# A change to a kernel

A Trainium2 kernel in raw Bass. Each change is traced through the code before it is run; then its result is given, and at the end why.

## The inputs

From the reference program:

~~~python
D_MODEL = 1024
BATCH = 1
SEQ = 1024
DEPTH = 2
GRID_W = 64
CTX_LEN = 256
N_GROUPS = 4
GROUP_W = D_MODEL // N_GROUPS
MIX_W = N_GROUPS * GROUP_W
N_H = 4
HEAD_DIM = GROUP_W // N_H
ROT_DIM = HEAD_DIM // 2
ROPE_THETA = 10000.0
Q_BLOCK = 128
DIFF_QK = HEAD_DIM // 2
MLA_Q_RANK = D_MODEL // 4
MLA_KV_RANK = D_MODEL // 8
MLA_NOPE = HEAD_DIM
MLA_ROPE = ROT_DIM
GLA_DK = HEAD_DIM // 2
GLA_GATE_RANK = 16
GLA_GATE_NORM = 16.0
RET_DK = HEAD_DIM // 2
CHUNK = 64
FFN_HIDDEN = -(-8 * D_MODEL // (3 * 256)) * 256
RMS_EPS = 1e-6
IN_SIZES = (
    N_H * 2 * DIFF_QK, N_H * 2 * DIFF_QK, N_H * HEAD_DIM,
    MLA_Q_RANK, MLA_KV_RANK, MLA_ROPE,
    N_H * GLA_DK, N_H * GLA_DK, N_H * HEAD_DIM, N_H * HEAD_DIM,
    GLA_GATE_RANK, GLA_GATE_RANK,
    N_H * RET_DK, N_H * RET_DK, N_H * HEAD_DIM, N_H * HEAD_DIM,
)
IN_WIDTH = sum(IN_SIZES)
IN_SPLITS = tuple(int(s) for s in np.cumsum(IN_SIZES)[:-1])
kernel_name = 'hybrid_parallel_group_dit_trunk'
def setup_inputs(seed: int = 0) -> dict:
    key = jax.random.key(seed)
    ks = jax.random.split(key, 22)
    def nrm(k, shape, s):
        return jax.random.normal(k, shape, jnp.float32) * s
    eps = 2.0 ** (-5.0 - np.arange(N_H))
    ret_logit = jnp.asarray(np.log((1.0 - eps) / eps).astype(np.float32))
    return {
        'x': nrm(ks[0], (BATCH, SEQ, D_MODEL), 1.0),
        'c': nrm(ks[1], (BATCH, D_MODEL), 1.0),
        'ctx': nrm(ks[2], (BATCH, CTX_LEN, D_MODEL), 1.0),
        'c_ctx': nrm(ks[3], (D_MODEL,), 1.0),
        'ada_w': nrm(ks[4], (DEPTH, D_MODEL, 6 * D_MODEL), 0.5 * D_MODEL ** -0.5),
        'ada_b': nrm(ks[5], (DEPTH, 6 * D_MODEL), 0.02),
        'norm_g': 1.0 + nrm(ks[6], (DEPTH, 4, D_MODEL), 0.02),
        'w_in': nrm(ks[7], (DEPTH, D_MODEL, IN_WIDTH), D_MODEL ** -0.5),
        'diff_lam': nrm(ks[8], (DEPTH, 4, DIFF_QK), 0.1),
        'diff_norm': 1.0 + nrm(ks[9], (DEPTH, HEAD_DIM), 0.02),
        'mla_q_norm': 1.0 + nrm(ks[10], (DEPTH, MLA_Q_RANK), 0.02),
        'mla_kv_norm': 1.0 + nrm(ks[11], (DEPTH, MLA_KV_RANK), 0.02),
        'mla_w_uq': nrm(ks[12], (DEPTH, MLA_Q_RANK, N_H * (MLA_NOPE + MLA_ROPE)), MLA_Q_RANK ** -0.5),
        'mla_w_ukv': nrm(ks[13], (DEPTH, MLA_KV_RANK, N_H * (MLA_NOPE + HEAD_DIM)), MLA_KV_RANK ** -0.5),
        'gla_w_gate': nrm(ks[14], (DEPTH, 2, GLA_GATE_RANK, N_H * GLA_DK), GLA_GATE_RANK ** -0.5),
        'gla_b_gate': nrm(ks[15], (DEPTH, 2, N_H * GLA_DK), 0.1),
        'gla_norm': 1.0 + nrm(ks[16], (DEPTH, HEAD_DIM), 0.02),
        'ret_decay': ret_logit + nrm(ks[17], (DEPTH, 2, N_H), 0.01),
        'ret_norm': 1.0 + nrm(ks[18], (DEPTH, HEAD_DIM), 0.02),
        'w_out': nrm(ks[19], (DEPTH, MIX_W, D_MODEL), MIX_W ** -0.5),
        'ffn_w_in': nrm(ks[20], (DEPTH, D_MODEL, 2 * FFN_HIDDEN), D_MODEL ** -0.5),
        'ffn_w_out': nrm(ks[21], (DEPTH, FFN_HIDDEN, D_MODEL), FFN_HIDDEN ** -0.5),
    }
def setup_inputs(seed=0):
    import zlib
    import numpy as np
    out = dict(_drawn_inputs(seed))
    spreads = {}
    factors = {'diff_lam': 5.914,
     'diff_norm': 8.0,
     'mla_q_norm': 8.0,
     'mla_kv_norm': 8.0,
     'gla_b_gate': 5.286,
     'gla_norm': 8.0,
     'ret_norm': 8.0}
    for name, (base, spread) in spreads.items():
        noise = np.random.default_rng([zlib.crc32(name.encode()), seed]).standard_normal(out[name].shape)
        drawn = base * np.exp(spread * noise) if base else spread * noise
        out[name] = jnp.asarray(drawn.astype(out[name].dtype))
    for name, factor in factors.items():
        out[name] = (out[name] * factor).astype(out[name].dtype)
    return out
~~~

## The kernel

This version passes the check below. Parts that the changes do not touch are left out, as marked.

~~~python
from contextlib import ExitStack
import concourse.bass as bass
from concourse import mybir
F32 = mybir.dt.float32
F32R = mybir.dt.float32r
ALU = mybir.AluOpType
ACT = mybir.ActivationFunctionType
AX = mybir.AxisListType
P = 128
BANK = 512
D = 1024
KD = D // P
CTX, LAT = 256, 1024
N = CTX + LAT
NT = N // P
CT = CTX // P
DEPTH = 2
NH = 4
HD = 64
DK = 32
# ... lines 21 to 26 left out
HID = 2816
KH = HID // P
EPS = 1e-6
GATE_NORM = 16.0
# ... lines 31 to 34 left out
IN_W = 0
# ... lines 36 to 38 left out
IN_CHUNKS = 8
IN_C = IN_W // IN_CHUNKS
ADA_FIRST = 2 * KD
# ... lines 42 to 46 left out
R_H = 0
R_A = KD * N
# ... lines 49 to 54 left out
R_GZ = R_VD + NT * 256
R_B = R_GZ + 2 * N
ARENA = 50048
H_LO, H_HI = R_H, R_A
MIX_LO, MIX_HI = R_H, ARENA - KD * N
FFN_T = BANK
# ... lines 61 to 67 left out
def build(nc, t):
    ctx = ExitStack()
    with ctx:
        def sb(name, shape):
            return ctx.enter_context(nc.sbuf_tensor(name, shape, F32))
        made = {}
        def sem(name):
            if name not in made:
                made[name] = ctx.enter_context(nc.semaphore(name))
            return made[name]
# ... lines 78 to 80 left out
        xdram = nc.dram_tensor("xdram", [P, KD, N], F32).ap()
# ... lines 82 to 84 left out
        def region(start, *dims, parts=P, dtype=F32):
            size = 1
            for d in dims:
                size *= d
            assert start + size <= ARENA
            key = (start, size, dtype is F32R)
            if key not in placed:
                name = f"{'part' if dtype is F32R else 'region'}_{start}_{size}"
                placed[key] = nc.alloc_sbuf_tensor_at(name, [P, size], dtype, offset=arena_at + 4 * start)
            a = placed[key][0:parts, :]
            if len(dims) == 2:
                a = a.rearrange("p (a b) -> p a b", a=dims[0])
            if len(dims) == 3:
                a = a.rearrange("p (a b c) -> p a b c", a=dims[0], b=dims[1])
            if len(dims) == 4:
                a = a.rearrange("p (a b c d) -> p a b c d", a=dims[0], b=dims[1], c=dims[2])
            return a
        def region_r(start, *dims):
            return region(start, *dims, dtype=F32R)
        psum = ctx.enter_context(nc.psum_tensor("psum", [P, 8 * BANK], F32))
        def bank(b, n=BANK, parts=P):
            return psum[0:parts, b * BANK:b * BANK + n]
        ident = sb("ident", [P, P])
        ones = sb("ones", [P, P])
        eps = sb("eps", [P, 1])
# ... lines 110 to 121 left out
        mods_v = mods[:].rearrange("p (l w k s) -> p l w k s", l=DEPTH, w=6, k=KD)
# ... lines 123 to 145 left out
        def handover(who, eng):
            turn[who] += 1
            eng.drain().then_inc(sem("stage_done"), 1)
            eng.wait_ge(sem("stage_done"), 5 * turn[who])
        def first_token(layer, last_part):
# ... lines 151 to 183 stand in the diff
            mixers = l + (j > 0)
# ... lines 185 to 197 stand in the diff
        _at = [R_H + 2 * IN_W]
        def take(*dims, parts=P):
            size = 1
            for d in dims:
                size *= d
# ... lines 203 to 214 left out
        T_SS, T_SR, T_RS, T_RT = (take(NT, 2) for _ in range(4))
# ... lines 216 to 247 left out
        ST_R = take(NT, 2, HD)
        edge = take(2 * P)
        assert _at[0] <= ARENA
        ST_G = region(R_GZ, NC, 2, HD)
# ... lines 252 to 254 left out
        A_PM = [take(N) for _ in range(2)]
        A_PD = [take(N) for _ in range(2)]
        A_PW = take(N)
# ... lines 258 to 278 left out
        def att_tiles(count, eng, slot):
            def tile(i, first):
                for m in range(SLOTS):
                    def half(j):
# ... lines 283 to 304 left out
        class Att:
            def __init__(self, first, count, base, nk, steps):
                self.first, self.count, self.base, self.nk = first, count, base, nk
                self.pieces = att_pieces(nk)
                self.per = sum(p is not None for p in self.pieces)
                self.steps = steps
# ... lines 311 to 316 left out
            def bank(self, q, p):
                return TURNED + (self.per * q + p) % 2
            def has(self, at):
                return at is not None and self.pieces[at[2]] is not None
        def att_loops(l):
# ... lines 322 to 326 left out
            out.append(Att(CT, NT - CT, NT if l else CT, NT, steps))
            return out
        _at[0] = R_A
        F_HM = [take(D) for _ in range(NT)]
# ... lines 331 to 337 stand in the diff
        PREP_CHUNKS = NT // 2
        FIN_CHUNKS = (7, 3)
        prep_chunk = [ADA_FIRST // ADA_M, ADA_FIRST // ADA_M + PREP_CHUNKS + FIN_CHUNKS[0]]
# ... lines 341 to 357 left out
        FREE = {
            "pe": dict(in_made1=10, yb_made=2, gate_made=1,
                       up_made=1),
            "act": dict(in_kept0=2, yb_kept=2,
                        silu_done=1, proj_out=16),
# ... lines 363 to 368 left out
        block = ctx.enter_context(nc.Block())
        @block.sync
        def _(sp):
# ... lines 372 to 383 left out
            def first_modulation():
                for c in range(ADA_FIRST // ADA_M):
                    sp.dma_start(region(R_H + c * ADA_M * D, ADA_M * D), t["ada_w"][c]).then_inc(sem(f"ada0_in{c}"), 16)
                handover("sp", sp)
            def small(l):
                for dst, src in ((wuq, t["w_uq"][l]), (wukv, t["w_ukv"][l]), (bgate[:], t["b_gate"][l]),
# ... lines 390 to 392 left out
                    sp.dma_start(dst, src).then_inc(sem("small_in"), 16)
                sp.wait_ge(sem("wgate_zero"), l + 1)
                for d in range(2):
                    sp.dma_start(wgate[d * GR:(d + 1) * GR, d, :], t["w_gate"][l, :, d, :]).then_inc(sem("small_in"), 16)
            def load_win(l, u, s):
# ... lines 398 to 419 stand in the diff
                    sp.wait_ge(sem("half_made"), l * NT + n - SLOTS_IN + 1)
                src = t["ada_w"][prep_chunk[l] + n // 2].rearrange("p (k n) -> p k n", k=KD)
                sp.dma_start(P_ADA[n % SLOTS_IN], src[:, :, n % 2 * ADA_HALF:(n % 2 + 1) * ADA_HALF]
# ... lines 423 to 492 left out
            def finish(l):
                sp.dma_start(F_OUTG, t["out_g"][l].partition_broadcast(P)).then_inc(sem("outg_in"), 16)
                first, second = fin_batches(l)
                def load_tile(i):
# ... lines 497 to 500 left out
                    for dst, src in ((F_HM[i][:, 0:512], rows(att)), (F_HM[i][:, 512:1024], rows(scans)),
                                     (F_G[i][:, 0:256], rows(proj)[:, COL["gr"]:COL["gr"] + 256]),
                                     (F_G[i][:, 256:512], rows(proj)[:, COL["rg"]:COL["rg"] + 256])):
                        sp.dma_start(dst, src).then_inc(sem(f"fin_in{i % len(first)}"), 16)
# ... lines 505 to 517 left out
                handover("sp", sp)
            def project_back(l, block=None):
# ... lines 520 to 531 stand in the diff
            def hidden(l, block):
                with sp.Fori(0, KH) as u:
                    for half in range(2):
                        sp.wait_ge(sem(f"wf_ready{half}"), block[0] * KH + u + 1)
                        sp.dma_start(region(WF[half][0], KD * P), t["ffn_in"][l, u, half]
                                     ).then_inc(sem(f"wf_in{half}"), 16)
                handover("sp", sp)
# ... lines 539 to 554 left out
        def _(pe):
            mm = nc.tensor.matmul
            def mm3(out, a, b, start, stop):
                mm(out, a[0], b[0], start=start, stop=False)
                mm(out, a[0], b[1], start=False, stop=False)
                return mm(out, a[1], b[0], start=False, stop=stop)
# ... lines 561 to 570 left out
            def modulation_turn(out, rows, n_m):
                for m in range(n_m):
# ... lines 573 to 578 stand in the diff
                    modulation_rows(bank(c), region(R_H + c * ADA_M * D, KD, BANK)).then_inc(sem("ada0_made"), 1)
                pe.wait_ge(sem("ada0_kept"), ADA_FIRST // ADA_M)
# ... lines 581 to 602 stand in the diff
                with pe.Fori(0, IN_CHUNKS // 2) as u:
                    for s in range(2):
                        w = [region_r(at + s * KD * IN_C, KD, IN_C) for at in (WIN_HI, WIN_LO)]
# ... lines 606 to 853 left out
            def project_back(l, block=None):
                per, kk, src_at, _, w_at, units, chunks, t0, n = back(l, block)
                src = [region_r(at, KD if per == 1 else KH, N if per == 1 else FFN_T) for at in src_at]
                pieces = spans(t0) if per == 1 else [(0, n)]
                first = t0 if per == 1 else 0
                _, hi, lo = unit_slots(w_at, block, kk * P)
                with pe.Fori(0, KD // 2) as u:
                    for s in range(2):
                        for j in range(per):
                            slot = j if per == 2 else s
                            w = [region_r(at, kk, P) for at in (hi[slot], lo[slot])]
                            pe.wait_ge(sem("wb_ready"), units + per * (2 * u + s) + j + 3)
                            if j == 0:
                                pe.wait_ge(sem("yb_kept"), chunks + 2 * u + s + 1)
                            for a, m in pieces:
                                out = psum[:, 3 * s * BANK + a - first:3 * s * BANK + a - first + m]
                                for k in range(kk):
                                    last = mm3(out, [x[:, k, :] for x in w], [x[:, j * kk + k, a:a + m] for x in src],
                                               start=(j == 0 and k == 0), stop=(j == per - 1 and k == kk - 1))
                            last.then_inc(sem("yb_made"), 1)
                handover("pe", pe)
# ... lines 875 to 889 stand in the diff
            for l in range(DEPTH):
                project(l)
# ... lines 892 to 903 left out
        def _(act):
            activation = nc.scalar.activation
            free("act", act)
            act.wait_ge(sem("const_in"), 16 * 7)
# ... lines 908 to 950 stand in the diff
                    act.wait_ge(sem(f"win_in{s}"), 16 * (l * (IN_CHUNKS // 2) + c + 1))
                    nc.scalar.copy(region_r(WIN_HI + s * KD * IN_C, KD * IN_C), region(WIN_LO + s * KD * IN_C, KD * IN_C)
                                   ).then_inc(sem("win_hi"), 1)
                def chunk(u, s, is_last):
# ... lines 955 to 965 left out
                    act.dma_start(proj.rearrange("(t p) (c w) -> p t c w", p=P, w=IN_C)[:, :, 2 * u + s, :],
                                  region(WIN_OUT, NT, IN_C)).then_inc(sem("proj_out"), 16)
# ... lines 968 to 975 left out
            def prepare(l):
# ... lines 977 to 1005 left out
                def keep_products(i):
# ... lines 1007 to 1014 left out
                    root = T_RS[:, i, 1:2]
# ... lines 1016 to 1146 left out
            def attend(l):
                for a in att_loops(l):
# ... lines 1149 to 1159 left out
                    def keep_turned(i, q, p):
# ... lines 1161 to 1164 left out
                        first, end = a.pieces[p]
# ... lines 1166 to 1183 left out
            def finish(l):
                first, second = fin_batches(l)
                def square(i):
                    act.wait_ge(sem(f"fin_in{i % len(first)}"), 64 * (2 * l + i // len(first) + 1))
                    if i >= 2:
                        act.wait_ge(sem("fin_ss"), fin_base[l] + i - 1)
                    activation(F_SQ[i % 2], F_HM[i], ACT.Square).then_inc(sem("fin_sq"), 1)
                def roots(b):
                    i, end = b[0], b[-1] + 1
# ... lines 1193 to 1195 left out
                def gate(i):
# ... lines 1197 to 1226 left out
            def project_back(l, block=None):
                per, kk, _, dst_at, w_at, units, chunks, t0, n = back(l, block)
                raw, hi, _ = unit_slots(w_at, block, kk * P)
                def chunk(c, s, is_first):
                    for j in range(per):
# ... lines 1232 to 1235 left out
                        nc.scalar.copy(region_r(hi[slot], kk * P), region(raw[slot], kk * P)
                                       ).then_inc(sem("wb_hi"), 1)
                    if not is_first:
                        keep(c - 1, 1 - s)
# ... lines 1240 to 1246 stand in the diff
                for s in range(2):
                    chunk(s, s, s == 0)
                with act.Fori(1, KD // 2) as u:
# ... lines 1250 to 1253 left out
            def hidden(l, block):
                index, t0, n = block
                def part(u, half):
                    act.wait_ge(sem(f"wf_in{half}"), 16 * (index * KH + u + 1))
                    act.wait_ge(sem("up_made" if half else "gate_made"), index * KH + u + 1)
                    nc.scalar.copy(region_r(WF[half][1], KD * P), region(WF[half][0], KD * P)
                                   ).then_inc(sem(f"wf_hi{half}"), 1)
                def gate(u):
                    act.wait_ge(sem("gate_made"), index * KH + u + 2)
                    act.wait_ge(sem("up_done"), index * KH + u + 1)
                    activation(region(SILU_AT, n), bank(0, n), ACT.Silu).then_inc(sem("silu_done"), 1)
                def product_part(u):
                    act.wait_ge(sem("up_done"), index * KH + u + 2)
                    nc.scalar.copy(region_r(ACT_HI, KH, FFN_T)[:, u, 0:n], region(ACT_LO, KH, FFN_T)[:, u, 0:n]
                                   ).then_inc(sem("act_hi"), 1)
# ... lines 1269 to 1281 stand in the diff
            for l in range(DEPTH):
                project(l)
# ... lines 1284 to 1295 left out
        def _(dve):
# ... lines 1297 to 1333 left out
            def first_modulation():
# ... lines 1335 to 1342 left out
                keep_modulation(bank(4, 2 * ADA_FIRST), 0, ADA_FIRST)
                dve.drain()
                with_gain(0, 1, 0)
# ... lines 1346 to 1389 stand in the diff
                def part(c, s):
                    dve.wait_ge(sem("win_hi"), l * IN_CHUNKS + c + 1)
                    lo = WIN_LO + s * KD * IN_C
                    rest(region_r(lo, KD * IN_C), region(lo, KD * IN_C), region_r(WIN_HI + s * KD * IN_C, KD * IN_C)
# ... lines 1394 to 1422 left out
            def rotate(out, x, scratch, tok, nh, root=None):
                xc, xs = scratch
                half = DK // 2
# ... lines 1426 to 1636 left out
            def attend(l):
                for a in att_loops(l):
# ... lines 1639 to 1643 left out
                    def join_maps(i, h):
# ... lines 1645 to 1651 left out
                        first, other = A_PD[h % 2][:, 0:a.nk * P], A_PW[:, 0:a.nk * P]
# ... lines 1653 to 1676 left out
            def finish(l):
# ... lines 1678 to 1690 left out
                def scale(i):
# ... lines 1692 to 1712 left out
                first, second = fin_batches(l)
# ... lines 1714 to 1728 left out
                for ll, row, gain in (((0, 2, 1), (0, 4, 2), (0, 5, 3), (1, 1, 0)), ((1, 2, 1), (1, 4, 2), (1, 5, 3)))[l]:
                    with_gain(ll, row, gain)
                handover("dve", dve)
# ... lines 1732 to 1738 stand in the diff
                        dve.wait_ge(sem("wb_hi"), units + per * c + j + 1)
                        rest(region_r(lo[slot], kk * P), region(raw[slot], kk * P), region_r(hi[slot], kk * P)
                             ).then_inc(sem("wb_ready"), 1)
                def add(c):
                    dve.wait_ge(sem("sq_made"), chunks + c + 1)
                    v.tensor_tensor(total, total, new, ALU.add).then_inc(sem("sq_added"), 1)
# ... lines 1745 to 1747 left out
                v.tensor_copy(total, new).then_inc(sem("sq_added"), 1)
# ... lines 1749 to 1754 left out
            def hidden(l, block):
                index, t0, n = block
                def part(u, half):
                    dve.wait_ge(sem(f"wf_hi{half}"), index * KH + u + 1)
                    raw, hi, lo = WF[half]
                    rest(region_r(lo, KD * P), region(raw, KD * P), region_r(hi, KD * P)
                         ).then_inc(sem(f"wf_ready{half}"), 1)
                def product(u):
                    dve.wait_ge(sem("up_made"), index * KH + u + 2)
                    dve.wait_ge(sem("silu_done"), index * KH + u + 2)
                    x = region(ACT_LO, KH, FFN_T)[:, u, 0:n]
                    v.tensor_tensor(x, region(SILU_AT, n), bank(1, n), ALU.mult).then_inc(sem("up_done"), 1)
                    dve.wait_ge(sem("act_hi"), index * KH + u + 1)
# ... lines 1768 to 1778 stand in the diff
            for l in range(DEPTH):
                project(l)
# ... lines 1781 to 1792 left out
        def _(pool):
            def idle():
                handover("pool", pool)
# ... lines 1796 to 1845 left out
            def stage_queries(tok, c):
                for part, at in enumerate((Q_HI, Q_HI, R_QKD)):
                    for j in range(NH):
                        src = region_r(at, 2, NT, P)[j * DK:(j + 1) * DK, c, tok, :]
# ... lines 1850 to 1893 left out
            def prepare(l):
                def rotate(out, x, scratch, tok, nh):
                    xc, xs = scratch
                    half = DK // 2
# ... lines 1898 to 1902 left out
                for i in range(NT):
# ... lines 1904 to 1910 left out
                    rotate(T_RR, x[:, COL["rq"]:COL["rq"] + 8 * DK].rearrange("p (h d) -> p h d", h=8), T_S[2], i, 8)
# ... lines 1912 to 1919 stand in the diff
                prepare(l)
                scan(l)
# ... lines 1922 to 1929 stand in the diff
    tok = np.arange(LAT)
# ... lines 1931 to 1935 left out
    cos[CTX:] = np.tile(np.cos(ang), (1, 2))
    sin[CTX:] = np.tile(np.sin(ang), (1, 2))
# ... lines 1938 to 1946 left out
    at = np.arange(CH, dtype=np.float32)
# ... lines 1948 to 1997 left out
~~~

## The check

Each version is built for the chip and then run in the instruction-level simulator with its race detector on. The run must end, and the outputs must be finite and agree with the reference within bounds. A version can fail by a data race, a semaphore race, a deadlock, NaN or inf, wrong values, a read of memory that it has not written, or a refusal by the build. The simulator fills memory that was never written with NaN and refuses most reads of bytes that still belong to an earlier tile.

## Change 1, to the kernel above

~~~diff
--- before.py
+++ after.py
@@ -151,33 +151,74 @@
             return CTX if last_part and layer == DEPTH - 1 else 0
         def spans(c0):
             return [(c, min(BANK, N - c)) for c in range(c0, N, BANK)]
-        def streams(c0):
-            return ([(1, 0, CTX)] if c0 == 0 else []) + [(0, CTX, N)]
+        def streams(a, b):
+            return [(st, max(a, lo), min(b, hi)) for st, lo, hi in ((1, 0, CTX), (0, CTX, N)) if max(a, lo) < min(b, hi)]
         Y1 = R_A + KD * N
         X_AT = R_A + 2 * KD * N
-        NORMS = [dict(y=None, pre=0, layer=0, c0=0)]
-        for _l in range(DEPTH):
-            NORMS.append(dict(y=Y1, gate=2, gain=1, pre=3, layer=_l, c0=first_token(_l, True)))
-            NORMS.append(dict(y=R_H, gate=5, gain=3, pre=0 if _l < DEPTH - 1 else None, layer=_l,
-                              c0=first_token(_l, True)))
-        for _n in NORMS:
-            _n["pre_layer"] = _n["layer"] + (_n.get("gate") == 5)
-        sq_count, read_count, rs_count = [], [], []
-        _a = _b = _c = 0
-        for _n in NORMS:
-            sq_count.append(_a)
-            read_count.append(_b)
-            rs_count.append(_c)
-            _a += KD * (_n["pre"] is not None)
-            _b += KD * (_n["pre"] is not None) + (_n["y"] is not None)
-            _c += (_n["y"] is not None) + (_n["pre"] is not None)
-        SQ_SUM, SQ_NEW = H_HI, H_HI + N
-        N_SQ, N_TMP, N_RS = X_AT + KD * N, X_AT + (KD + 2) * N, X_AT + (KD + 4) * N
-        WIN_LO, WIN_HI, WIN_OUT = Y1, Y1 + 2 * KD * IN_C, Y1 + 4 * KD * IN_C
-        assert WIN_OUT + NT * IN_C <= R_B
         def blocks(l):
             before = len(spans(0)) if l else 0
             return [(before + j, a, n) for j, (a, n) in enumerate(spans(first_token(l, True)))]
+        class Renewal:
+            def __init__(self, layer, is_ffn, span, has_y, x_at, y_at):
+                self.is_ffn, self.has_y, self.x_at, self.y_at = is_ffn, has_y, x_at, y_at
+                self.a, self.b = span
+                self.n = self.b - self.a
+                self.layer, self.gate = layer, 5 if is_ffn else 2
+                self.pre_layer = layer + is_ffn if has_y else 0
+                self.pre = (0 if is_ffn or not has_y else 3) if self.pre_layer < DEPTH else None
+                self.index = len(RENEWALS)
+                self.grown = sum(r.has_y for r in RENEWALS)
+                self.given = sum(r.pre is not None for r in RENEWALS)
+                self.summed = layer + (len(blocks(0)) if layer else 0) + (1 + sum(
+                    r.is_ffn and r.layer == layer for r in RENEWALS) if is_ffn else 0)
+                RENEWALS.append(self)
+            def x(self, k):
+                return region(self.x_at, KD, N)[:, k, self.a:self.b]
+            def y(self, k):
+                return region(self.y_at, KD, N)[:, k, self.a:self.b]
+            def y_root(self):
+                at = 4 * BANK + (0 if self.is_ffn else self.a - first_token(self.layer, True))
+                return psum[:, at:at + self.n]
+            def x_root(self):
+                at = (7 if self.has_y else 5) * BANK
+                return psum[:, at:at + self.n]
+        RENEWALS = []
+        Renewal(0, False, (0, N), False, X_AT, Y1)
+        for _l in range(DEPTH):
+            for _ffn in (False, True):
+                for _, _a, _n in blocks(_l):
+                    Renewal(_l, _ffn, (_a, _a + _n), True, H_HI if _ffn else R_H, R_H if _ffn else H_HI)
+        def renewals(l, is_ffn):
+            return [r for r in RENEWALS if r.has_y and r.layer == l and r.is_ffn == is_ffn]
+        def alone(i):
+            if i == 0:
+                return RENEWALS[0]
+            return renewals((i - 1) // 2, False)[0] if i % 2 else renewals((i - 1) // 2, True)[-1]
+        class Weave:
+            def __init__(self, r, first, per):
+                units = -(-KD // per)
+                self.r, self.y_rooted = r, first
+                self.grow = {k: first + 1 + k // per for k in range(KD)}
+                self.square = {k: u + 1 for k, u in self.grow.items()}
+                self.x_summed = first + units + 3
+                self.scale = {k: self.x_summed + 1 + k // per for k in range(KD)}
+                self.round = {k: u + 1 for k, u in self.scale.items()}
+                self.rest = {k: u + 2 for k, u in self.scale.items()}
+                assert (self.rest if r.pre is not None else self.square)[KD - 1] < KH
+        def woven(l, block):
+            j = block[0] - blocks(l)[0][0]
+            if j:
+                return [Weave(renewals(l, True)[j - 1], 1, 3 if block[2] == FFN_T else 2)]
+            return [Weave(r, 1 + 9 * i, 3 if r.n == FFN_T else 4) for i, r in enumerate(renewals(l, False)[1:])]
+        def steps_at(when, u):
+            return [k for k in range(KD) if when[k] == u]
+        def sum_totals(r):
+            lone = [alone(i) for i in range(2 * DEPTH + 1)]
+            return sum(q.pre is not None and q not in lone for q in RENEWALS[:r.index])
+        def squares_at(block):
+            return (Y1, Y1 + N) if block is None else (H_HI, H_HI + N)
+        WIN_LO, WIN_HI, WIN_OUT = Y1, Y1 + 2 * KD * IN_C, Y1 + 4 * KD * IN_C
+        assert WIN_OUT + NT * IN_C <= R_B
         def back(l, block=None):
             j = 0 if block is None else block[0] - (len(spans(0)) if l else 0) + 1
             done = l * (len(spans(0)) + 1) + j
@@ -185,13 +226,13 @@
             units = KD * (2 * done - mixers)
             if block is None:
                 c0 = first_token(l, True)
-                return 1, KD, (MIX_HI, MIX_LO), Y1, R_A + 2 * N, units, KD * done, c0, N - c0
+                return 1, KD, (MIX_HI, MIX_LO), H_HI, Y1 + 2 * N, units, KD * done, c0, N - c0
             return 2, KH // 2, (ACT_HI, ACT_LO), R_H, W_AT, units, KD * done, block[1], block[2]
         def unit_slots(w_at, block, size):
-            second = w_at + 5 * size if block is None else H_HI + 2 * N if block[1] + block[2] == N else w_at
+            second = w_at + 5 * size if block is None else w_at
             return [w_at, second], [w_at + (1 + i) * size for i in range(2)], [w_at + (3 + i) * size for i in range(2)]
         assert W_AT + 5 * UNIT <= ARENA
-        assert R_A + 2 * N + 6 * KD * P <= Y1
+        assert Y1 + 2 * N + 6 * KD * P <= MIX_HI
         WF = [[W_AT + (3 * half + i) * KD * P for i in range(3)] for half in range(2)]
         SILU_AT = W_AT + 6 * KD * P
         assert SILU_AT + FFN_T <= ARENA
@@ -331,7 +372,7 @@
         F_G = [take(512) for _ in range(NT)]
         F_SQ, F_OUTG = [take(D) for _ in range(2)], take(D)
         F_SS, F_SR, F_RS, F_RT = (take(NT, 16) for _ in range(4))
-        ADA_ROWS0 = region(R_B, ADA_FIRST * P)
+        ADA_ROWS0 = region(X_AT + KD * N, ADA_FIRST * P)
         F_ADA = [take(KD, BANK) for _ in range(2)]
         F_ROWS = take(BANK)
         assert _at[0] <= MIX_HI
@@ -398,22 +439,10 @@
                 sp.dma_start(region(WIN_LO + s * KD * IN_C, KD * IN_C), t["w_in"][l, 2 * u + s]
                              ).then_inc(sem(f"win_in{s}"), 16)
             def norm(i):
-                n = NORMS[i]
-                c0 = n["c0"]
-                src = t["x"] if i <= 1 else xdram
-                for k in range(KD):
-                    sp.dma_start(region(X_AT, KD, N)[:, k, c0:N], src[:, k, c0:N]).then_inc(sem(f"x_in{k}"), 16)
-                if n["pre"] == 0:
+                r = alone(i)
+                if r.pre == 0:
                     for s in range(2):
-                        load_win(n["pre_layer"], 0, s)
-                if n["y"] is not None:
-                    last = n["pre"] is None
-                    for k in range(KD):
-                        sp.wait_ge(sem("x_new"), (i - 1) * KD + k + 1)
-                        xk = region(X_AT, KD, N)[:, k, c0:N]
-                        dst = t["out"][:, k, :] if last else xdram[:, k, c0:N]
-                        sp.dma_start(dst, xk).then_inc(sem("x_out"), 16)
-                    sp.wait_ge(sem("x_out"), 16 * KD * i)
+                        load_win(r.pre_layer, 0, s)
                 handover("sp", sp)
             def load_half(l, n):
                 if n >= SLOTS_IN:
@@ -520,12 +549,12 @@
                 per, kk, _, _, w_at, units, _, _, _ = back(l, block)
                 w = t["w_out"] if block is None else t["ffn_out"]
                 raw = unit_slots(w_at, block, kk * P)[0]
-                alone = int(raw[0] == raw[1])
+                single = int(raw[0] == raw[1])
                 with sp.Fori(0, KD // 2) as u:
                     for s in range(2):
                         for j in range(per):
                             slot = j if per == 2 else s
-                            sp.wait_ge(sem("wb_ready"), units + per * (2 * u + s) + j + 1 + alone)
+                            sp.wait_ge(sem("wb_ready"), units + per * (2 * u + s) + j + 1 + single)
                             sp.dma_start(region(raw[slot], kk * P), w[l, 2 * u + s, :, j * kk * P:(j + 1) * kk * P]
                                          ).then_inc(sem(f"wb_in{slot}"), 16)
                 handover("sp", sp)
@@ -573,6 +602,7 @@
                     last = mm(out[:, 2 * m:2 * m + 2], rows[:, m * P:(m + 1) * P], sel[:], start=True, stop=True)
                 return last
             def first_modulation():
+                sum_x(RENEWALS[0])
                 pe.wait_ge(sem("sil_ready"), 1)
                 for c in range(ADA_FIRST // ADA_M):
                     pe.wait_ge(sem(f"ada0_in{c}"), 16)
@@ -581,22 +611,26 @@
                 pe.wait_ge(sem("sel_ready"), 1)
                 modulation_turn(bank(4), ADA_ROWS0, ADA_FIRST).then_inc(sem("ada0_turned"), 1)
                 handover("pe", pe)
+            def sum_x(r):
+                for k in range(KD):
+                    pe.wait_ge(sem("sq_ready"), r.given * KD + k + 1)
+                    for c in range(0, r.n, BANK):
+                        w = min(BANK, r.n - c)
+                        last = mm(r.x_root()[:, c:c + w], ones[:], r.y(k)[:, c:c + w], start=(k == 0), stop=(k == KD - 1))
+                last.then_inc(sem("x_summed"), 1)
+            def sum_y(r):
+                a, b = (r.a, r.b) if r.is_ffn else (first_token(r.layer, True), N)
+                total = region(squares_at(r.is_ffn or None)[0], N)
+                for c in range(a, b, BANK):
+                    w = min(BANK, b - c)
+                    last = mm(psum[:, 4 * BANK + c - a:4 * BANK + c - a + w], ones[:], total[:, c:c + w], start=True, stop=True)
+                last.then_inc(sem("y_summed"), 1)
             def norm(i):
-                n = NORMS[i]
-                c0 = n["c0"]
-                if n["y"] is not None:
-                    for c, w in spans(c0):
-                        last = mm(psum[:, c - c0:c - c0 + w], ones[:], region(SQ_SUM, N)[:, c:c + w], start=True, stop=True)
-                    last.then_inc(sem("sq_read"), 1)
-                if n["pre"] is not None:
-                    if n["y"] is not None:
-                        pe.wait_ge(sem("rstd_ready"), rs_count[i] + 1)
-                    for k in range(KD):
-                        pe.wait_ge(sem("sq_ready"), sq_count[i] + k + 1)
-                        for c, w in spans(c0):
-                            last = mm(psum[:, c - c0:c - c0 + w], ones[:], region(N_SQ, 2, N)[:, k % 2, c:c + w],
-                                      start=(k == 0), stop=(k == KD - 1))
-                        last.then_inc(sem("sq_read"), 1)
+                r = alone(i)
+                if r.has_y:
+                    sum_y(r)
+                    if r.pre is not None:
+                        sum_x(r)
                 handover("pe", pe)
             def project(l):
                 h = [region_r(at, KD, N) for at in (H_HI, H_LO)]
@@ -875,15 +909,28 @@
             def hidden(l, block):
                 index, t0, n = block
                 h = [region_r(at, KD, N) for at in (H_HI, H_LO)]
-                with pe.Fori(0, KH) as u:
-                    for half in range(2):
-                        w = [region_r(at, KD, P) for at in WF[half][1:]]
-                        pe.wait_ge(sem(f"wf_ready{half}"), index * KH + u + 2)
-                        pe.wait_ge(sem("up_done" if half else "silu_done"), index * KH + u + 1)
-                        for k in range(KD):
-                            last = mm3(bank(half, n), [x[:, k, :] for x in w], [x[:, k, t0:t0 + n] for x in h],
-                                       start=(k == 0), stop=(k == KD - 1))
-                        last.then_inc(sem("up_made" if half else "gate_made"), 1)
+                def units(start, end):
+                    with pe.Fori(start, end) as u:
+                        for half in range(2):
+                            w = [region_r(at, KD, P) for at in WF[half][1:]]
+                            pe.wait_ge(sem(f"wf_ready{half}"), index * KH + u + 2)
+                            pe.wait_ge(sem("up_done" if half else "silu_done"), index * KH + u + 1)
+                            for k in range(KD):
+                                last = mm3(bank(half, n), [x[:, k, :] for x in w], [x[:, k, t0:t0 + n] for x in h],
+                                           start=(k == 0), stop=(k == KD - 1))
+                            last.then_inc(sem("up_made" if half else "gate_made"), 1)
+                done = 0
+                for w_ in woven(l, block):
+                    r = w_.r
+                    if r.is_ffn:
+                        sum_y(r)
+                    if r.pre is not None:
+                        units(done, w_.x_summed)
+                        done = w_.x_summed
+                        pe.wait_ge(sem("sq_total"), sum_totals(r) + 1)
+                        pe.wait_ge(sem("h_normed"), r.given * KD)
+                        mm(r.x_root(), ones[:], r.y(0), start=True, stop=True).then_inc(sem("x_summed"), 1)
+                units(done, KH)
                 handover("pe", pe)
             first_modulation()
             norm(0)
@@ -908,43 +955,44 @@
             act.wait_ge(sem("const_set"), 1)
             activation(sil[:, 0:2 * KD], sil_in[:], ACT.Silu).then_inc(sem("sil_ready"), 1)
             def first_modulation():
+                for k in range(KD):
+                    square(RENEWALS[0], k)
+                root(RENEWALS[0].x_root(), "x_summed", 0, "x_root")
                 for c in range(ADA_FIRST // ADA_M):
                     act.wait_ge(sem("ada0_made"), c + 1)
                     nc.scalar.copy(ADA_ROWS0[:, c * BANK:(c + 1) * BANK], bank(c)
                                    ).then_inc(sem("ada0_kept"), 1)
                 handover("act", act)
+            def root(r_at, summed, count, name):
+                act.wait_ge(sem(summed), count + 1)
+                activation(r_at, r_at, ACT.Ln, scale=1.0 / D, bias=eps[:, 0:1])
+                act.drain()
+                activation(r_at, r_at, ACT.Exp, scale=-0.5).then_inc(sem(name), 1)
+            def square(r, k):
+                if r.has_y:
+                    act.wait_ge(sem("x_new"), r.grown * KD + k + 1)
+                else:
+                    act.wait_ge(sem(f"x_in{k // 2}"), 16)
+                activation(r.y(k), r.x(k), ACT.Square).then_inc(sem("sq_ready"), 1)
+            def round_h(r, k):
+                act.wait_ge(sem("h_normed"), r.given * KD + k + 1)
+                m = mods_v[:, r.pre_layer]
+                for st, a, b in streams(r.a, r.b):
+                    last = activation(region_r(H_HI, KD, N)[:, k, a:b], region(R_H, KD, N)[:, k, a:b], ACT.Identity,
+                                      bias=m[:, r.pre, k, st:st + 1])
+                last.then_inc(sem("h_made"), 1)
             def norm(i):
-                n = NORMS[i]
-                c0 = n["c0"]
-                reads = read_count[i]
-                passes = [p for p in ("y", "pre") if n[p] is not None]
-                for pas, which in enumerate(passes):
-                    if which == "y":
-                        reads += 1
-                    else:
+                r = alone(i)
+                if r.has_y:
+                    c0 = first_token(r.layer, True)
+                    root(r.y_root() if r.is_ffn else psum[:, 4 * BANK:4 * BANK + N - c0], "y_summed", r.summed, "y_root")
+                if r.pre is not None:
+                    if r.has_y:
                         for k in range(KD):
-                            if n["y"] is None:
-                                act.wait_ge(sem(f"x_in{k}"), 16 * (i + 1))
-                            else:
-                                act.wait_ge(sem("x_new"), (i - 1) * KD + k + 1)
-                            if k >= 2:
-                                act.wait_ge(sem("sq_read"), reads + k - 1)
-                            activation(region(N_SQ, 2, N)[:, k % 2, c0:N], region(X_AT, KD, N)[:, k, c0:N], ACT.Square
-                                       ).then_inc(sem("sq_ready"), 1)
-                        reads += KD
-                    act.wait_ge(sem("sq_read"), reads)
-                    r = region(N_RS + pas * N, N)
-                    activation(r[:, c0:N], psum[:, 0:N - c0], ACT.Ln, scale=1.0 / D, bias=eps[:, 0:1])
-                    act.drain()
-                    activation(r[:, c0:N], r[:, c0:N], ACT.Exp, scale=-0.5).then_inc(sem("rstd_ready"), 1)
-                if n["pre"] is not None:
+                            square(r, k)
+                        root(r.x_root(), "x_summed", r.given, "x_root")
                     for k in range(KD):
-                        act.wait_ge(sem("h_normed"), KD * i + k + 1)
-                        hk, hi = region(R_H, KD, N)[:, k, :], region_r(H_HI, KD, N)[:, k, :]
-                        m = mods_v[:, n["pre_layer"]]
-                        for st, a, b in streams(c0):
-                            last = activation(hi[:, a:b], hk[:, a:b], ACT.Identity, bias=m[:, n["pre"], k, st:st + 1])
-                        last.then_inc(sem("h_made"), 1)
+                        round_h(r, k)
                 handover("act", act)
             def project(l):
                 def part(c, s):
@@ -1240,7 +1288,7 @@
                 def keep(c, s):
                     act.wait_ge(sem("sq_added"), chunks + c + 1)
                     act.wait_ge(sem("yb_made"), units + per * (c + 1) + 2)
-                    activation(region(SQ_NEW, N)[:, t0:t0 + n], psum[:, 3 * s * BANK:3 * s * BANK + n], ACT.Square
+                    activation(region(squares_at(block)[1], N)[:, t0:t0 + n], psum[:, 3 * s * BANK:3 * s * BANK + n], ACT.Square
                                ).then_inc(sem("sq_made"), 1)
                     nc.scalar.copy(region(dst_at, KD, N)[:, c, t0:t0 + n], psum[:, 3 * s * BANK:3 * s * BANK + n]
                                    ).then_inc(sem("yb_kept"), 1)
@@ -1269,13 +1317,27 @@
                 part(0, 0)
                 part(0, 1)
                 activation(silu_warm[:], eps[:], ACT.Silu)
-                with act.Fori(1, KH) as u:
+                def renew(u):
+                    for w in woven(l, block):
+                        r = w.r
+                        if r.is_ffn and w.y_rooted == u:
+                            root(r.y_root(), "y_summed", r.summed, "y_root")
+                        if r.pre is not None:
+                            for k in steps_at(w.square, u):
+                                square(r, k)
+                            if w.x_summed == u:
+                                root(r.x_root(), "x_summed", r.given, "x_root")
+                            for k in steps_at(w.round, u):
+                                round_h(r, k)
+                for u in range(1, KH):
                     part(u, 0)
                     gate(u - 1)
+                    renew(u - 1)
                     part(u, 1)
                     product_part(u - 1)
                 gate(KH - 1)
                 product_part(KH - 1)
+                renew(KH - 1)
                 handover("act", act)
             first_modulation()
             norm(0)
@@ -1346,44 +1408,48 @@
                 handover("dve", dve)
             def rest(lo, x, hi):
                 return v.tensor_tensor(lo, x, hi.bitcast(F32), ALU.subtract)
-            def rest_of_h(i, k, c0):
-                dve.wait_ge(sem("h_made"), KD * i + k + 1)
-                shift = mods_v[:, NORMS[i]["pre_layer"], NORMS[i]["pre"], k]
-                for st, a, b in streams(c0):
+            def grow(r, ks):
+                dve.wait_ge(sem("y_root"), r.summed + 1)
+                for k in ks:
+                    v.tensor_tensor(r.y(k), r.y(k), r.y_root(), ALU.mult)
+                dve.drain()
+                for k in ks:
+                    dve.wait_ge(sem(f"x_in{k // 2}"), 16 * (r.index + 1))
+                    for st, a, b in streams(r.a, r.b):
+                        x = region(r.x_at, KD, N)[:, k, a:b]
+                        last = v.scalar_tensor_tensor(out=x, in0=region(r.y_at, KD, N)[:, k, a:b],
+                                                      scalar=mods_v[:, r.layer, r.gate, k, st:st + 1], in1=x,
+                                                      op0=ALU.mult, op1=ALU.add)
+                    last.then_inc(sem("x_new"), 1)
+            def scale_h(r, k):
+                if k == 0:
+                    dve.wait_ge(sem("x_root"), r.given + 1)
+                    if r.has_y:
+                        dve.wait_ge(sem("x_out"), 16 * KD * (r.grown + 1))
+                scale = mods_v[:, r.pre_layer, r.pre + 1, k]
+                for st, a, b in streams(r.a, r.b):
+                    last = v.scalar_tensor_tensor(out=region(R_H, KD, N)[:, k, a:b], in0=region(r.x_at, KD, N)[:, k, a:b],
+                                                  scalar=scale[:, st:st + 1], in1=r.x_root()[:, a - r.a:b - r.a],
+                                                  op0=ALU.mult, op1=ALU.mult)
+                last.then_inc(sem("h_normed"), 1)
+            def rest_of_h(r, k):
+                dve.wait_ge(sem("h_made"), r.given * KD + k + 1)
+                shift = mods_v[:, r.pre_layer, r.pre, k]
+                for st, a, b in streams(r.a, r.b):
                     v.scalar_tensor_tensor(out=region_r(H_LO, KD, N)[:, k, a:b], in0=region(R_H, KD, N)[:, k, a:b],
                                            scalar=shift[:, st:st + 1], in1=region_r(H_HI, KD, N)[:, k, a:b].bitcast(F32),
                                            op0=ALU.add, op1=ALU.subtract)
             def norm(i):
-                n = NORMS[i]
-                c0 = n["c0"]
-                x, h = region(X_AT, KD, N), region(R_H, KD, N)
-                if n["y"] is not None:
-                    y, r = region(n["y"], KD, N), region(N_RS, N)
-                    dve.wait_ge(sem("rstd_ready"), rs_count[i] + 1)
+                r = alone(i)
+                if r.has_y:
                     for k in range(KD):
-                        tmp = region(N_TMP, 2, N)[:, k % 2, :]
-                        v.tensor_tensor(tmp[:, c0:N], y[:, k, c0:N], r[:, c0:N], ALU.mult)
-                        dve.wait_ge(sem(f"x_in{k}"), 16 * (i + 1))
-                        dve.drain()
-                        for st, a, b in streams(c0):
-                            last = v.scalar_tensor_tensor(out=x[:, k, a:b], in0=tmp[:, a:b],
-                                                          scalar=mods_v[:, n["layer"], n["gate"], k, st:st + 1],
-                                                          in1=x[:, k, a:b], op0=ALU.mult, op1=ALU.add)
-                        last.then_inc(sem("x_new"), 1)
-                if n["pre"] is not None:
-                    pas = int(n["y"] is not None)
-                    r = region(N_RS + pas * N, N)
-                    dve.wait_ge(sem("rstd_ready"), rs_count[i] + pas + 1)
+                        grow(r, [k])
+                if r.pre is not None:
                     for k in range(KD):
-                        dve.wait_ge(sem(f"x_in{k}"), 16 * (i + 1))
-                        scale = mods_v[:, n["pre_layer"], n["pre"] + 1, k]
-                        for st, a, b in streams(c0):
-                            last = v.scalar_tensor_tensor(out=h[:, k, a:b], in0=x[:, k, a:b], scalar=scale[:, st:st + 1],
-                                                          in1=r[:, a:b], op0=ALU.mult, op1=ALU.mult)
-                        last.then_inc(sem("h_normed"), 1)
+                        scale_h(r, k)
                         if k >= 1:
-                            rest_of_h(i, k - 1, c0)
-                    rest_of_h(i, KD - 1, c0)
+                            rest_of_h(r, k - 1)
+                    rest_of_h(r, KD - 1)
                 handover("dve", dve)
             def project(l):
                 v.memset(wgate, 0.0).then_inc(sem("wgate_zero"), 1)
@@ -1732,7 +1798,7 @@
             def project_back(l, block=None):
                 per, kk, _, _, w_at, units, chunks, t0, n = back(l, block)
                 raw, hi, lo = unit_slots(w_at, block, kk * P)
-                total, new = (region(at, N)[:, t0:t0 + n] for at in (SQ_SUM, SQ_NEW))
+                total, new = (region(at, N)[:, t0:t0 + n] for at in squares_at(block))
                 def chunk(c, s):
                     for j in range(per):
                         slot = j if per == 2 else s
@@ -1768,11 +1834,24 @@
                     rest(region_r(ACT_LO, KH, FFN_T)[:, u, 0:n], x, region_r(ACT_HI, KH, FFN_T)[:, u, 0:n])
                 part(0, 0)
                 part(0, 1)
-                with dve.Fori(1, KH) as u:
+                def renew(u):
+                    for w in woven(l, block):
+                        r = w.r
+                        ks = steps_at(w.grow, u)
+                        if ks:
+                            grow(r, ks)
+                        if r.pre is not None:
+                            for k in steps_at(w.scale, u):
+                                scale_h(r, k)
+                            for k in steps_at(w.rest, u):
+                                rest_of_h(r, k)
+                for u in range(1, KH):
                     part(u, 0)
                     part(u, 1)
                     product(u - 1)
+                    renew(u - 1)
                 product(KH - 1)
+                renew(KH - 1)
                 handover("dve", dve)
             first_modulation()
             norm(0)
@@ -1912,8 +1991,42 @@
                     rotate(T_RM[i % 2], x[:, COL["mr"]:COL["mr"] + DK].unsqueeze(1), T_S[1], i, 1
                            ).then_inc(sem("rest_roped"), 1)
                 handover("pool", pool)
+            def load_x(r):
+                if r.has_y and r.is_ffn:
+                    pool.wait_ge(sem("y_summed"), r.summed + 1)
+                src = xdram if r.is_ffn or r.layer else t["x"]
+                for k in range(0, KD, 2):
+                    pool.dma_start(r.x(slice(k, k + 2)), src[:, k:k + 2, r.a:r.b]).then_inc(sem(f"x_in{k // 2}"), 16)
+            def store_x(r, k):
+                pool.wait_ge(sem("x_new"), r.grown * KD + k + 1)
+                dst = t["out"][:, k, r.a - CTX:r.b - CTX] if r.pre is None else xdram[:, k, r.a:r.b]
+                pool.dma_start(dst, r.x(k)).then_inc(sem("x_out"), 16)
+            def norm(i):
+                r = alone(i)
+                if r.has_y:
+                    load_x(r)
+                    for k in range(KD):
+                        store_x(r, k)
+                    pool.wait_ge(sem("x_out"), 16 * KD * (r.grown + 1))
+                handover("pool", pool)
+            def hidden(l, block):
+                rs = [w.r for w in woven(l, block)]
+                for r in rs:
+                    load_x(r)
+                    for k in range(KD):
+                        store_x(r, k)
+                        if r.pre is not None:
+                            pool.wait_ge(sem("sq_ready"), r.given * KD + k + 1)
+                            if k:
+                                nc.gpsimd.tensor_tensor(r.y(0), r.y(0), r.y(k), ALU.add)
+                                last = pool.drain()
+                    if r.pre is not None:
+                        last.then_inc(sem("sq_total"), 1)
+                pool.wait_ge(sem("x_out"), 16 * KD * (rs[-1].grown + 1))
+                handover("pool", pool)
+            load_x(RENEWALS[0])
             idle()
-            idle()
+            norm(0)
             pool.wait_ge(sem("const_in"), 16 * 7)
             for l in range(DEPTH):
                 idle()
@@ -1922,8 +2035,12 @@
                 stack(l)
                 attend(l)
                 finish(l)
-                for _ in range(3 + 2 * len(blocks(l))):
+                idle()
+                norm(2 * l + 1)
+                for block_ in blocks(l):
+                    hidden(l, block_)
                     idle()
+                norm(2 * l + 2)
 def constants():
     import numpy as np
     c = {"c_ident": np.eye(P, dtype=np.float32)}
~~~

### Trace

1. Hunks in order.
- `streams(a, b)` clips to a span. `Renewal`, `Weave`, `woven`, `alone` and `sum_totals` replace `NORMS`.
- Mixer `back`: output now at `H_HI`, weights at `Y1 + 2 * N`. `unit_slots` loses its last-block case.
- `ADA_ROWS0` moves to `X_AT + KD * N`.
- sp: `norm` keeps only the window loads; `alone` becomes `single`.
- pe: `sum_x`, `sum_y`, split `hidden`; semaphores `x_summed`, `y_summed`.
- act: `root`, `square`, `round_h`, unrolled `hidden` with `renew`; semaphores `x_root`, `y_root`.
- act/dve `project_back`: squares through `squares_at`.
- dve: `grow`, `scale_h`, `rest_of_h`, `renew`.
- pool: x loads and stores, partial sums, `sq_total`.

2. Layout. KD*N = 10240, so R_H=H_LO=0, H_HI=10240, Y1=20480, X_AT=30720, MIX_HI=50048-10240=39808. Mixer squares take 20480..23040. Weights take six units of 1024 from 23040, ending at 29184, below 39808 as asserted. Output takes 10240..20480. Nothing meets MIX_LO (0..10240) or MIX_HI. `ADA_ROWS0` takes 40960..43008, right after x at X_AT, inside ARENA. The placement of `ACT_HI`, `ACT_LO`, `W_AT` is left out.

3. Renewal list. `blocks(0)` is (0,0,512),(1,512,512),(2,1024,256); `blocks(1)` is (3,256,512),(4,768,512). Order: R0; F0 F1 F2; T0 T1 T2; then layer 1 F0' F1'; T0' T1'. Program order is norm(0)=R0, norm(1)=F0, hidden 0 = F1,F2, hidden 1 = T0, hidden 2 = T1, norm(2)=T2, norm(3)=F0', hidden = F1', hidden = T0', norm(4)=T1'. This matches `index`, `grown` and `given`, so `x_in` at 16*(index+1) counts rightly.

4. `summed`: F at layer 0 gives 0; T0,T1,T2 give 1,2,3; layer 1 F gives 1+3=4; T' give 5,6. PE increments `y_summed` once in each mixer norm and once per FFN block, the same sequence. `sum_totals`: F1 0, F2 1, T0 2, T1 3, F1' 4; pool increments only for these. The counts agree.

5. Start. Act squares from X_AT into Y1 after `x_in{k // 2}` reaches 16; PE sums into banks 5..7 (1280 columns). `modulation_rows` writes `bank(c)` and the turn writes bank 4, so with ADA_FIRST*P = 2048 rows in 512-wide banks, c is 0..3. Banks are disjoint. Can sp's `load_win` into Y1 overwrite squares still being read? It comes after sp's first handover, which needs PE's handover, issued after `sum_x` and its drain. Ordered.

6. R0's `scale_h` lacks an `x_in` wait. The chain x_in, `sq_ready`, `x_summed`, `x_root` supplies it. It reads x_root in PSUM as its only PSUM operand, legal for VectorE; `grow` likewise has one PSUM input.

7. F0 in norm(1): x loads into R_H columns 0..512, after handover from PE's reads of MIX_LO. `sum_y` fills banks 4..6 from Y1. `grow` multiplies y in H_HI, drains, then adds into x. The drain matters because VectorE program order alone does not protect a read after a write. Act overwrites y(k) only after `x_new` for k. `scale_h` writes R_H in place over x: stores are covered by `x_out` 16*KD*(grown+1), squares by `x_root`. `rest_of_h` waits `h_made`.

8. T renewals: x_at=H_HI, y_at=R_H. Squares totals lie at H_HI and H_HI+N, the finished block's columns. Does pool's x load destroy the total before `sum_y`? `pool.wait_ge(sem("y_summed"), r.summed + 1)` precedes it. `round_h` overwrites x in H_HI only after `h_normed`, which follows the `x_out` wait. Later blocks keep separate columns, and the old raw slot at `H_HI + 2 * N`, which would now cross live h, is gone.

9. PSUM in hidden: gate/up use banks 0,1; x_root bank 7; mixer y roots 5 and 6 for F1,F2; FFN root bank 4. FFN `project_back` uses banks 0 and 3. Reuse of bank 7 by F2 while dve reads F1's root? `pe.wait_ge(sem("h_normed"), r.given * KD)` requires all earlier scaling, closing it.

10. Weave times. F1 (first=1, per 3): grow 2..4, square 3..5, x_summed 7, scale 8..10, round 9..11, rest 10..12. F2 (first=10, per 4): grow 11,12, square 12,13, x_summed 15, scale 16,17, rest 18,19. T1 beside the 256 block (per 2): grow 2..5, square 3..6, x_summed 8, rest up to 14. All lie under 22.

11. Deadlock between PE and act: PE runs units 0..6, then waits `sq_total`. The last square, renew(5), is in act iteration 6, which needs gate unit 5 only. Act's root at renew(7) is in iteration 8, after gate unit 7, which PE issues after the sum. For F2 the last square is in act iteration 14 and PE stops before unit 15. No cycle.

12. Deadlock between act and dve: dve renew(u) follows product(u), which waits `act_hi` from act's product_part(u), after act renew(u). Act renew(u) needs dve renew(u-1) at most (square after grow, round after scale), and that needs act iteration u, already complete. Dve root and round needs come from act renew(u-1) or earlier for scale and rest. Consistent at the first trip (no steps at unit 0) and last (none at 21).

13. Pool: each store waits `x_new`; where `r.pre` is not None, a `sq_ready` wait follows the store. Act's squares do not need later stores, and dve's `x_out` wait comes at scale, after all squares. The adds into y(0) have a drain after each; elementwise work stays on each core's own partitions, and SBUF only is used. `sq_total` sits on the last drain, which the Trainium skill's PSUM page names as a proper completion barrier. `last` is unbound only where pre is None and unused.

14. DRAM: FFN loads of xdram follow mixer stores, since pool waits `x_out` at the end of norm and hidden. Layer 1 reads xdram through `r.layer`. Final stores shift by CTX and are awaited. In-flight `x_out` increments are waited only at full totals; the next renewal's stores follow dve's later `grow`.

15. Modulation for layer 1 is now needed during layer 0's hidden. `with_gain(1,1,0)` runs in `finish(0)`, and 16 + 4*(5+7) = 64 rows reach past layer 0's 48 by exactly rows 0 and 1 of layer 1. Available.

16. Handover counts: pool formerly idled 3+2*len(blocks); now idle, norm, (hidden, idle) per block, norm, the same. `single` is now 1 for every FFN block, with raw slots equal, so sp's extra wait matches. Stale uses of `NORMS` or `SQ_SUM` in omitted lines cannot be seen.

17. No fault follows from the printed lines. The riskiest access is pool loading x over the squares total in H_HI, closed by the `y_summed` wait; bank 7 reuse is closed by `h_normed`. The forecast is a pass, with residual doubt over unseen layout lines and the dense ordering.

Verdict before the run: it passes the check (chance of passing: 82 in 100).

### Result

The version passed the check. It also gave the right result on a Trainium2 chip.

## Why change 1 passed

A near version failed with a semaphore race:

~~~text
SemaphoreRace: DVE (I-14753) waits for semaphore $216 x_in0 >= 48, which can be met by Pool (I-18231) (incremented it to 48) and also by Pool (I-18235) (incremented it to 64): on hardware the wait may pass after either.
~~~

From that version to this one:

~~~diff
--- before.py
+++ after.py
@@ -2014,5 +2014,4 @@
                 for r in rs:
                     load_x(r)
-                for r in rs:
                     for k in range(KD):
                         store_x(r, k)
~~~

The place most easily broken is the shared load semaphore in Pool's `hidden` when one block renews two spans, F1 and F2 beside layer 0's first block. Both loads use `x_in0` to `x_in3`. DVE's `grow` waits for `16 * (r.index + 1)`, which is 48 for F1 (index 2) and 64 for F2 (index 3).

In the near version every `load_x(r)` ran before any `store_x`, so both loads could be in flight on one semaphore. The message names this: DVE's wait for `x_in0 >= 48` can be met by I-18231, which takes it to 48, or I-18235, which takes it to 64. Those counts are the targets of F1's and F2's loads, and the two numbers are four apart, as `load_x` issues four DMAs.

The deciding rule is on the Trainium skill's DMA page: a DMA's engines post their increments separately, so a later DMA's early increments can fill an earlier one's count while its data is still landing.

The passing version has a single `for r in rs:`, so F2's load is issued only after F1's eight `store_x` calls. Each runs `pool.wait_ge(sem("x_new"), r.grown * KD + k + 1)`, and DVE posts that `x_new` only after its own `x_in` wait. The last store therefore shows that DVE's F1 waits on all four semaphores have passed. The near version's effect on a chip was not run.

The trace in hindsight. The forecast was right. Steps 11 and 12 decided the absence of deadlock and their unit numbers recount correctly, but no step closed the risk the near version exposes. Step 3 checked only that "`x_in` at 16*(index+1) counts rightly", a final total; step 14 asked the in-flight question of `x_out` alone. Step 13 quotes the `x_new` waits without drawing from them that F2's load is held back. Step 17 therefore named other accesses as riskiest. Steps 2 and 16 leave the placement of `ACT_HI`, `ACT_LO`, `W_AT` and uses in omitted lines open; the simulator found no fault there.

To carry over. When a change makes several loads reuse one DMA semaphore and the consumer waits for each load by its own count, check that the consumer's wait for each load has passed, or that the increments it counts have all been posted, before the next load on it is issued; matching final totals are not enough, because the engines of two DMAs in flight increment separately.
